# A change to a kernel

A Trainium2 kernel in raw Bass. Each change is traced through the code before it is run; then its result is given, and at the end why.

## The inputs

From the reference program:

~~~python
D_MODEL = 1024
BATCH = 1
SEQ = 256
DEPTH = 2
BLOCK = 128
EPS = 1e-6
NEG = -1e30
MLA_HEADS = 8
MLA_Q_RANK = 256
MLA_KV_RANK = 128
MLA_NOPE = 64
MLA_ROPE = 32
MLA_V = 64
MLA_WIDTH = MLA_HEADS * MLA_V
ROPE_THETA = 10000.0
SWA_HEADS = 8
SWA_KV_HEADS = 2
SWA_GROUP = SWA_HEADS // SWA_KV_HEADS
SWA_HEAD_DIM = 64
SWA_WINDOW = 128
SWA_WIDTH = SWA_HEADS * SWA_HEAD_DIM
SWA_KV_WIDTH = SWA_KV_HEADS * SWA_HEAD_DIM
DIFF_HEADS = 4
DIFF_HEAD_DIM = 64
DIFF_WIDTH = DIFF_HEADS * 2 * DIFF_HEAD_DIM
REL_BUCKETS = 32
REL_MAX_DIST = 128
REL_HEADS = SWA_HEADS + DIFF_HEADS
N_BRANCH = 3
IN_SPLITS = (MLA_Q_RANK, MLA_KV_RANK, MLA_ROPE, MLA_WIDTH,
             SWA_WIDTH, SWA_KV_WIDTH, SWA_KV_WIDTH, SWA_WIDTH,
             DIFF_WIDTH, DIFF_WIDTH, DIFF_WIDTH, DIFF_WIDTH,
             N_BRANCH * D_MODEL)
IN_COLS = sum(IN_SPLITS)
DEPTH_2 = 1
GRID_W = 64
CTX_LEN = 256
NA_HEAD_DIM = 64
N_NA_HEADS = (D_MODEL // 2) // NA_HEAD_DIM
NA_WIN_H = 8
NA_WIN_W = 16
def setup_inputs(seed=0):
    out = dict(first_inputs(seed))
    for name, value in second_inputs(seed + 1).items():
        if name != "x":
            out[name + "_2"] = value
    return out
def setup_inputs(seed=0):
    import zlib
    import numpy as np
    out = dict(_drawn_inputs(seed))
    spreads = {}
    factors = {'g_q': 2.696, 'sink': 8.0, 'g_post2_2': 4.34, 'na_rpb_2': 7.704}
    for name, (base, spread) in spreads.items():
        noise = np.random.default_rng([zlib.crc32(name.encode()), seed]).standard_normal(out[name].shape)
        drawn = base * np.exp(spread * noise) if base else spread * noise
        out[name] = jnp.asarray(drawn.astype(out[name].dtype))
    for name, factor in factors.items():
        out[name] = (out[name] * factor).astype(out[name].dtype)
    return out
~~~

## The kernel

This version passes the check below. Parts that the changes do not touch are left out, as marked.

~~~python
from contextlib import ExitStack
import math
import numpy as np
import concourse.bass as bass
from concourse import mybir
ALU = mybir.AluOpType
ACT = mybir.ActivationFunctionType
F32 = mybir.dt.float32
U32 = mybir.dt.uint32
AX_X = mybir.AxisListType.X
P = 128
D = 1024
# ... lines 13 to 28 left out
NE, CAP, FF = 16, 32, 2752
SLOT = 4 * 512
RING = 6
MRING = 7
def layer_loads():
    loads = []
# ... lines 35 to 61 left out
LOADS = layer_loads()
NLOAD = len(LOADS)
# ... lines 64 to 97 left out
JOBS = layer_jobs()
NJOB = len(JOBS)
BANKS = 3
# ... lines 101 to 124 left out
MOD_LOADS = 8
# ... lines 126 to 150 left out
    kind, h, _ = UNITS[u]
# ... lines 152 to 233 left out
class Signal:
    def __init__(self, sem, per=0, base=0):
        self.sem, self.per, self.base, self.l, self.n = sem, per, base, 0, 0
    def enter(self, l):
        self.l, self.n = l, 0
    def at(self, l, k):
        assert not isinstance(l, int) or l * self.per + k + self.base > 0, "a wait that has nothing to wait for"
        assert isinstance(l, int) or k + self.base > 0, "a wait that may be against zero"
        return l * self.per + k + self.base
    def up(self):
        self.n += 1
        return 1
    def last(self):
        return self.at(self.l, self.n)
# ... lines 248 to 254 left out
def second_loads():
    loads = []
# ... lines 257 to 319 left out
PLACE2 = [((MOD_LOADS + i) % RING, (MOD_LOADS + i) // RING) for i in range(len(LOADS2))]
# ... lines 321 to 333 left out
HALF = 11 * P
LAST = 10 * P
PIECE = [(0, 512), (512, 512), (1024, HALF - 1024)]
GROUP = P // CAP
MROW = 2 * FF
FOURTH, HALVES = [(2 * n, 2 * n + 1) for n in range(4)], [tuple(range(4 * n, 4 * n + 4)) for n in range(2)]
def expert_loads():
    loads, used = [], []
    rows = 0
    for e in range(NE):
        for n in range(8):
            loads.append((e, "both", n) if e == 0 else (e, ("gate", "up")[n % 2], n // 2))
            done = n < 7 if e == 0 else n < 6
            if done and (e == 0 or n % 2 == 0):
                rows += 1
            used.append(("rows", rows) if done else ("gate_up", 3 * e + 3))
        for n in range(5):
            loads.append((e, "down", n))
            rows += n < 3
            used.append(("rows", rows) if n < 3 else ("down", e + 1))
    return loads, used
# ... lines 355 to 366 stand in the diff
FULL = slots_full(MLOADS)
MLOAD_OF = {x: n for n, x in enumerate(MLOADS)}
def blocks_kernel(nc, A, out):
    scr_t5 = nc.dram_tensor("t5_rows", (12, 32, REL), F32, kind="Internal").ap()
    scr_na = nc.dram_tensor("na_rows", (120, 4096), F32, kind="Internal").ap()
    with ExitStack() as ctx:
        arena = ctx.enter_context(nc.sbuf_tensor("arena", [P, 53200], F32))
        psum = ctx.enter_context(nc.psum_tensor("banks", [P, 8, 512], F32))
        def sem(name):
            return ctx.enter_context(nc.semaphore(name))
        mark = [0]
        def take(n, at=None):
# ... lines 379 to 383 left out
        ring = take(RING * SLOT).rearrange("p (s n) -> p s n", s=RING)
# ... lines 385 to 427 left out
        def view(t, a, b):
            return t.rearrange("p (a b) -> p a b", a=a, b=b)
        ident, ones = C("ident"), C("ones")
        xv, xnv = view(x, 2, D), view(xn, 2, D)
# ... lines 432 to 455 left out
        s4 = small[:, 78:82]
# ... lines 457 to 467 left out
        bank = [psum[:, i, :] for i in range(BANKS)]
        SB = [psum[:, 3, :], psum[:, 4, :]]
        TB, OB, MB = psum[:, 5, :], psum[:, 6, :], psum[:, 7, :]
        OBv = view(OB, 2, S)
        ring_full = [sem(f"ring_full{i}") for i in range(RING)]
# ... lines 473 to 527 left out
        def leave(name):
            for s_ in by_engine[name]:
                if s_.per and s_ is not job_done:
                    assert s_.n == s_.per, (s_.sem.name if hasattr(s_.sem, "name") else s_, name, s_.n, s_.per)
# ... lines 532 to 543 left out
        def gate_rows(dve, loads, half, turns, cond, acc, part=range(4)):
            both = [i for i, n in sorted(loads.items()) if n == half]
            if part[0] == 0:
                for i in both:
                    dve.wait_ge(ring_full[(MOD_LOADS + i) % RING], 16 * (turns + (MOD_LOADS + i) // RING + 1))
# ... lines 549 to 577 left out
        def _(sp):
            sp.sem_inc(job_done.sem, NJOB - PRE)
            for s_ in (*bank_read, misc_read, pt_done):
                sp.sem_inc(s_.sem, 1)
            def load(l, i):
                name, r, k, c0, w = LOADS[i]
                s_ = turn_of(l, i) % RING
                sp.dma_start(view(ring[:, s_, 0:k * w], k, w), dram(name, l, r, k, c0, w)).then_inc(ring_full[s_], 16)
            def first_mods(turn, c, half):
                s_ = turn % RING
                src = A["w_mods"][0, 512 * half:512 * half + 512, 512 * c:512 * c + 512]
                sp.dma_start(view(ring[:, s_, :], 4, 512), src.rearrange("(k p) c -> p k c", p=P)).then_inc(ring_full[s_], 16)
            sp.dma_start(xv, A["x"][0].rearrange("(t p) d -> p t d", p=P)).then_inc(x_in, 16)
# ... lines 591 to 594 left out
            sp.wait_ge(job_done.sem, made(0, FIRST_MODS.index(("ada", 0)) - PRE))
            first_mods(MODS_B[1], 1, 1)
            load(0, 1)
            sp.wait_ge(job_done.sem, made(0, FIRST_MODS.index(("ada", 2)) - PRE))
            first_mods(MODS_B[2], 3, 0)
            first_mods(MODS_B[3], 3, 1)
            for l in range(LAYERS):
                for i in range(2 if l == 0 else 0, NLOAD):
                    if l == 0 and i < 8:
                        if turn_of(0, i) - RING in MODS_B:
                            sp.wait_ge(sum_read.sem, sum_read.at(0, MODS_B.index(turn_of(0, i) - RING) + 1))
                        else:
                            sp.wait_ge(part_done.sem, part_done.at(0, 1 if turn_of(0, i) - RING == EARLY[0] else 2))
                    elif i - RING in GATE_LOADS:
                        half_read = gate_read if GATE_LOADS[i - RING] == 1 else gate_sum
                        sp.wait_ge(half_read.sem, half_read.at(l, 2))
                    elif i - RING in KEYS_LOADS:
                        sp.wait_ge(ckv_done.sem, ckv_done.at(l, 1))
                    elif i >= RING:
                        sp.wait_ge(job_done.sem, made(l, LAST_USER[i - RING]))
                    else:
                        sp.wait_ge(job_done.sem, made(l - 1, LAST_USER[i - RING + NLOAD]))
                    load(l, i)
        @block.tensor
        def _(pe):
# ... lines 620 to 635 left out
            for j, (kind, c) in enumerate(FIRST_MODS, -PRE):
                b = bank_of(0, j)
                pe.wait_ge(reader(0, j), free(0, j))
                if kind == "ada":
                    for h in range(2):
                        i = MODS_A[c + h]
                        pe.wait_ge(ring_full[i % RING], 16)
# ... lines 643 to 654 left out
            for l in range(LAYERS):
                enter("pe", l)
                waited = set()
                def slot(i):
                    if i not in waited:
                        waited.add(i)
                        pe.wait_ge(ring_full[turn_of(l, i) % RING], 16 * (turn_of(l, i) // RING + 1))
# ... lines 662 to 674 left out
                def job(j, quarters=WHOLE):
                    kind, n, loads = JOBS[j]
# ... lines 677 to 901 left out
        def _(act):
# ... lines 903 to 925 left out
            for l in range(LAYERS):
# ... lines 927 to 947 left out
                nc.scalar.activation(E[:, 2 * S:3 * S], ckv, ACT.Square, scale=P ** -0.5).then_inc(sq_ready.sem, sq_ready.up())
# ... lines 949 to 982 left out
                def softmax_exp(u):
                    kind, h, c = UNITS[u]
                    act.wait_ge(mx_ready.sem, mx_ready.at(l, u + 1))
                    for t in range(2):
                        src = SB[u % 2][:, t * S:t * S + S] if kind == "mla" else Ev[:, u % 3, t * S:t * S + S]
                        ins = nc.scalar.activation(Ev[:, u % 3, t * S:t * S + S], src, ACT.Exp, bias=nmx[:, u % 3, t:t + 1],
                                                   scale=QK ** -0.5 if kind == "mla" else 1.0,
                                                   accum_out=den[:, u % 3, t:t + 1])
# ... lines 991 to 996 left out
                for t in range(TICKS):
# ... lines 998 to 1021 left out
                    if t - 1 in TURN and UNITS[t - 1][0] == "diff":
# ... lines 1023 to 1027 left out
                        nc.scalar.activation(th[:, 512:512 + S], OBv[:, m % 2, :], ACT.Square, scale=P ** -0.5).then_inc(sq_ready.sem, sq_ready.up())
# ... lines 1029 to 1039 left out
                else:
# ... lines 1041 to 1046 left out
                    for t in range(2):
                        nc.scalar.activation(cxs[:, D * t:D * t + D], cxv[:, t, :], ACT.Square, accum_out=css[:, t:t + 1]).then_inc(cxq.sem, cxq.up())
                for t in range(2):
                    for c in range(2):
# ... lines 1051 to 1053 left out
                        nc.scalar.activation(E[:, 512 * n:512 * n + 512] if n < 3 else th[:, 0:512], bank_of(l, j), ACT.Square,
                                             scale=0.5, accum_out=s4[:, n:n + 1]).then_inc(ysq.sem, ysq.up())
# ... lines 1056 to 1060 left out
                    nc.scalar.activation(xnv[:, t, :], xv[:, t, :], ACT.Square, accum_out=xss[:, t:t + 1]).then_inc(xsq.sem, xsq.up())
# ... lines 1062 to 1066 left out
        def _(pool):
# ... lines 1068 to 1082 left out
            for l in range(LAYERS):
# ... lines 1084 to 1086 left out
                pool.wait_ge(ring_full[at_ % RING], 16 * (at_ // RING + 1))
# ... lines 1088 to 1106 left out
        def _(dve):
# ... lines 1108 to 1117 left out
            def gated(l, t, c, j):
                a = slice(512 * c, 512 * c + 512)
                nc.vector.tensor_tensor(xnv[:, t, a], bank_of(l, j), G1[:, a], ALU.mult).then_inc(reader(l, j), 1)
# ... lines 1121 to 1123 left out
            def x_scale(b, t):
                dve.wait_ge(xrt.sem, xrt.at(b, t + 1))
                nc.vector.tensor_scalar(xnv[:, t, :], xv[:, t, :], xrs[:, t:t + 1], None, ALU.mult).then_inc(xn_ready.sem, xn_ready.up())
# ... lines 1127 to 1157 left out
            for n, turn in enumerate(MODS_B):
                s_, acc = turn % RING, th[:, 512 * (n // 2):512 * (n // 2) + 512]
                dve.wait_ge(ring_full[s_], 16 * (turn // RING + 1))
# ... lines 1161 to 1172 left out
            for l in range(LAYERS):
# ... lines 1174 to 1368 left out
                for t in range(2):
# ... lines 1370 to 1378 left out
                    nc.vector.tensor_tensor(ss[:, t:t + 1], s4[:, 2 * t:2 * t + 1], s4[:, 2 * t + 1:2 * t + 2], ALU.add).then_inc(v_own.sem, v_own.up())
# ... lines 1380 to 1393 left out
        def at(a, n):
            return arena[:, a:a + n]
# ... lines 1396 to 1405 left out
        G2 = take2(D)
# ... lines 1407 to 1440 left out
        msn, rsn = sm2[:, 132:140], sm2[:, 140:148]
# ... lines 1442 to 1446 left out
        assert len(mslot) == MRING and b2 + 3678 + 2 * MROW <= e0 - 162 and e0 + 782 + MROW <= 53200 - 35
# ... lines 1448 to 1453 left out
        OH, xsT, GT = part(MROW, 2 * NE * CAP, 8 * P, 2 * S)
        hidT, = part(a0 + 3 * MROW, 12 * 64)
        assert MROW + 2 * NE * CAP + 8 * P + 2 * S <= a0 and a0 + 3 * MROW + 12 * 64 <= 25600
        hid, mask, count = part(b2 + D, HALF, S, S)
        PA, aff, vals = part(b2 + D + 2048, 2 * S, 2 * NE, CAP)
        affT, affW = part(e0, S, S)
        aff = view(aff, 2, NE)
        own2 = Signal(sem("vector_step_2"))
        nab_in = sem("window_bias_in")
        vec2_in = sem("paired_vectors_in")
        row_done, row_read = Signal(sem("first_rows_2")), Signal(sem("first_rows_copied_2"))
# ... lines 1465 to 1471 stand in the diff
        lbx = Signal(sem("bound_exps"))
        lbs = Signal(sem("bound_shifted"))
        s2, mx2, ex2, pn2 = (Signal(sem(n)) for n in ("scores_2", "maximum_2", "exp_2", "probs_2"))
        t2, pt2, pv2, or2 = (Signal(sem(n)) for n in ("transposed_2", "copied_2", "values_2", "output_copied_2"))
        lf2, cs2, bx2, dx2, qk2 = (Signal(sem(n)) for n in ("forget_keys", "forget_logs", "decay_logs", "decay_exps",
                                                              "decayed"))
# ... lines 1478 to 1489 left out
        L2 = LAYERS
# ... lines 1491 to 1493 left out
        def _(sp):
            for i, (name, r, k, c0, w) in enumerate(LOADS2):
                if i < RING:
                    sp.wait_ge(job_done.sem, made(L2 - 1, LAST_USER[i - RING + NLOAD]))
                elif FREED2[i] in OWN_GATE:
                    half_read = gate_read if OWN_GATE[FREED2[i]] == 1 else gate_sum
                    sp.wait_ge(half_read.sem, half_read.at(L2, 2))
                elif FREED2[i] in LAST_GATE:
                    half_read = gate_read if LAST_GATE[FREED2[i]] == 1 else gate_sum
                    sp.wait_ge(half_read.sem, half_read.at(L2, 4))
                elif FREED2[i] in ROWS_OF:
                    sp.wait_ge(row_done.sem, row_done.at(0, ROWS_OF[FREED2[i]] + 1))
                else:
                    sp.wait_ge(job_done.sem, made(L2, LAST2[FREED2[i]]))
                s_ = PLACE2[i][0]
                src = (dram(name, LAYERS, r, k, c0, w) if name == "mods_now" else
                       A[name][LAYERS + 1 if name == "w_mods" else 0, r:r + k * P, c0:c0 + w].rearrange("(k p) c -> p k c", p=P))
                sp.dma_start(view(ring[:, s_, 0:k * w], k, w), src).then_inc(ring_full[s_], 16)
        @block.tensor
        def _(pe):
            waited = set()
            def slot(i):
                if i not in waited:
                    waited.add(i)
                    pe.wait_ge(ring_full[PLACE2[i][0]], 16 * (L2 * (NLOAD // RING) + PLACE2[i][1] + 1))
                _, _, k, _, w = LOADS2[i]
                return view(ring[:, PLACE2[i][0], 0:k * w], k, w)
            def job(j, quarters=WHOLE):
                kind, n, loads = JOBS2[j]
# ... lines 1523 to 1540 left out
                elif kind in ("gate2", "gate3"):
                    pe.wait_ge(gate_sum.sem, gate_sum.at(L2, n + (1 if kind == "gate2" else 3)))
                    acc = mrow2 if kind == "gate2" else acc2
# ... lines 1544 to 1568 left out
                elif kind in ("nv", "ih", "gh"):
                    lhs = hTv if kind == "gh" or n >= 2 else hcTv
# ... lines 1571 to 1687 left out
            for d in range(2):
                for t in range(2):
                    for h in range(4):
                        mm = pe.matmul(OT[t][:, h * P:h * P + P], AT[:, (2 * d + t) * 512 + h * P:(2 * d + t) * 512 + h * P + P],
                                       Vnv[:, 2 + t, h * P:h * P + P], start=d == 0 and h == 0, stop=False,
                                       skip_group_check=True)
# ... lines 1694 to 1751 left out
        def _(act):
# ... lines 1753 to 1784 left out
            for t in range(TICKS2):
                if t < UNITS2:
                    act.wait_ge(mx2.sem, mx2.at(0, t + 1))
                    nc.scalar.activation(Ev[:, t % 3, :], Ev[:, t % 3, :], ACT.Exp, bias=nm2[:, t % 3:t % 3 + 1],
                                         accum_out=dn2[:, t % 3:t % 3 + 1]).then_inc(ex2.sem, ex2.up())
# ... lines 1790 to 1806 left out
                if t == 4:
# ... lines 1808 to 1811 left out
                    act.dma_start(G2, A["g_post2_2"].to_broadcast([P, D])).then_inc(row3_in, 16)
# ... lines 1813 to 1836 left out
            for h in range(HG_H + 1):
# ... lines 1838 to 1843 left out
                if h < HG_H:
# ... lines 1845 to 1850 left out
                    if h == 0:
                        act.dma_start(view(mrow[:, 512:640], 4, 2 * NE), A["w_router_2"][0].rearrange("(b p j) e -> p b (j e)", p=P, j=2)).then_inc(wr_in, 16)
# ... lines 1853 to 1858 left out
            for t in range(2):
                nc.scalar.activation(th[:, 512 * t:512 * t + 512], OT[t], ACT.Square).then_inc(sq2.sem, sq2.up())
# ... lines 1861 to 1863 left out
            def output_squares(t):
                for c in range(2):
# ... lines 1866 to 1871 left out
                    nc.scalar.activation(E[:, 512 * n:512 * n + 512] if n < 3 else pT[:, 0:512], b, ACT.Square,
                                         accum_out=s4[:, n:n + 1]).then_inc(wsq.sem, wsq.up())
            def x_squares(t):
                act.wait_ge(xd2.sem, xd2.at(0, 2 * t + 2))
                nc.scalar.activation(xnv[:, t, :], xv[:, t, :], ACT.Square, accum_out=ss4[:, t:t + 1]).then_inc(xq2.sem, xq2.up())
# ... lines 1877 to 1881 left out
            def x_scaled(t):
                act.wait_ge(xr2.sem, xr2.at(0, t + 1))
                nc.scalar.activation(xnv[:, t, :], xv[:, t, :], ACT.Copy, scale=rsn[:, 2 + t:3 + t]).then_inc(xs2.sem, xs2.up())
            def router_exp(t):
                act.wait_ge(lg_ready.sem, lg_ready.at(0, t + 1))
                nc.scalar.activation(aff[:, t, :], aff[:, t, :], ACT.Exp, bias=msn[:, 4 + t:5 + t],
                                     accum_out=msn[:, 6 + t:7 + t]).then_inc(ex_ready.sem, ex_ready.up())
# ... lines 1889 to 1899 left out
        def _(pool):
# ... lines 1901 to 1919 left out
            nc.gpsimd.tensor_tensor(rsn[:, 0:4], msn[:, 0:4], half[:, 0:4], ALU.pow).then_inc(rs2.sem, rs2.up())
            pool.wait_ge(ms2.sem, ms2.at(0, 2))
            nc.gpsimd.tensor_tensor(rsn[:, 4:8], msn[:, 4:8], half[:, 0:4], ALU.pow).then_inc(rs2.sem, rs2.up())
            for t in range(2):
                pool.wait_ge(wms.sem, wms.at(0, t + 1))
                nc.gpsimd.tensor_tensor(rsn[:, t:t + 1], msn[:, t:t + 1], half[:, 0:1], ALU.pow).then_inc(wrt.sem, wrt.up())
                pool.wait_ge(xm2.sem, xm2.at(0, t + 1))
                nc.gpsimd.tensor_tensor(rsn[:, 2 + t:3 + t], msn[:, 2 + t:3 + t], half[:, 0:1], ALU.pow).then_inc(xr2.sem, xr2.up())
        @block.vector
        def _(dve):
# ... lines 1930 to 2118 left out
            nc.vector.tensor_tensor(wrs, wr, AB2[:, 8:16].unsqueeze(2).to_broadcast([P, 8, NE]), ALU.mult).then_inc(wr_ready.sem, wr_ready.up())
# ... lines 2120 to 2132 left out
            nc.vector.tensor_copy(bw, TB[:, 0:NE]).then_inc(bw_read.sem, bw_read.up())
            def output_gated(t, c):
# ... lines 2135 to 2137 left out
                nc.vector.tensor_tensor(xnv[:, t, a], b, G1[:, a], ALU.mult).then_inc(gated2.sem, gated2.up())
            def output_mean(t):
                dve.wait_ge(wsq.sem, wsq.at(0, 2 * t + 2))
                nc.vector.tensor_tensor(ss[:, t:t + 1], s4[:, 2 * t:2 * t + 1], s4[:, 2 * t + 1:2 * t + 2], ALU.add).then_inc(own2.sem, own2.up())
# ... lines 2142 to 2156 left out
            def router_maximum(t):
# ... lines 2158 to 2160 left out
                nc.vector.scalar_tensor_tensor(aff[:, t, :], (MB, SB[0])[t][:, 0:NE], rsn[:, 2 + t:3 + t], bw, ALU.mult, ALU.add).then_inc(own2.sem, own2.up())
                dve.wait_ge(own2.sem, own2.last())
                nc.vector.tensor_reduce(msn[:, 4 + t:5 + t], aff[:, t, :], AX_X, ALU.max, negate=True).then_inc(lg_ready.sem, lg_ready.up())
            def router_share(t):
                dve.wait_ge(ex_ready.sem, ex_ready.at(0, t + 1))
                nc.vector.reciprocal(rsn[:, 4 + t:5 + t], msn[:, 6 + t:7 + t]).then_inc(own2.sem, own2.up())
                dve.wait_ge(own2.sem, own2.last())
                nc.vector.tensor_scalar(aff[:, t, :], aff[:, t, :], rsn[:, 4 + t:5 + t], None, ALU.mult).then_inc(aff_ready.sem, aff_ready.up())
# ... lines 2169 to 2183 left out
        Y = G1
        OH = view(OH, 2, NE * CAP)
        xsT, GT, hTv3 = view(xsT, 8, P), view(GT, 2, S), view(hidT, 12, 64)
        acc = [SB[0], SB[1], TB, OB]
        moe_full = [sem(f"expert_slot_full{i}") for i in range(MRING)]
# ... lines 2189 to 2191 left out
        gx_done, gu_done, tt_done, dn_done, sc_done = (Signal(sem(n)) for n in (
            "tokens_gathered", "gate_up_done", "hidden_transposed", "down_done", "scattered"))
        rows_used = Signal(sem("weight_rows_used"))
        xs_ready, hid_ready, gt_ready, yv_ready = (Signal(sem(n)) for n in (
            "gathered_ready", "hidden_ready", "scatter_ready", "y_copied_vector"))
        tha_ready, ht_ready, ya_ready = (Signal(sem(n)) for n in ("expert_tanh", "hidden_copied", "y_copied_scalar"))
        own3 = own2
        tile_done = Signal(sem("output_tile_done"))
# ... lines 2200 to 2205 stand in the diff
                if n == 0:
                    sp.wait_ge(in2.sem, in2.at(0, 2 * HG_H))
                elif n == 3:
                    sp.wait_ge(hg2.sem, hg2.at(0, 2))
                elif n == 4:
                    sp.wait_ge(job_done.sem, made(L2, JOB2["oT", 1]))
                elif n == 5:
                    sp.wait_ge(job_done.sem, made(L2, JOB2["wo2", 3]))
                elif n == 6:
                    sp.wait_ge(wsq.sem, wsq.at(0, 4))
                    sp.wait_ge(routed.sem, routed.at(0, 2))
                elif n >= MRING:
                    reader_of, count_of = USED[n - MRING]
                    used = {"rows": rows_used, "gate_up": gu_done, "down": dn_done}[reader_of]
                    sp.wait_ge(used.sem, used.at(0, count_of))
# ... lines 2221 to 2226 stand in the diff
                    else:
                        for hf in range(2):
# ... lines 2229 to 2235 stand in the diff
                        sp.dma_start(slot[:, 4 * D:5 * D], w_[LAST:HALF, :]).then_inc(moe_full[s_], 16)
                elif kind == "both":
                    for k, name in enumerate(("w_gate_2", "w_up_2")):
                        src = A[name][0, e, 2 * P * (i // 2):2 * P * (i // 2) + 2 * P, :].rearrange("(p k) c -> k p c", k=2)[i % 2]
                        sp.dma_start(mslot[s_][:, FF * k:FF * k + FF], src).then_inc(moe_full[s_], 16)
                else:
                    src = A["w_gate_2" if kind == "gate" else "w_up_2"][0, e, 2 * P * i:2 * P * i + 2 * P, :]
                    sp.dma_start(mslot[s_], src.rearrange("(p k) c -> p (k c)", k=2)).then_inc(moe_full[s_], 16)
            for t in range(2):
                for c in range(2):
                    a = slice(512 * c, 512 * c + 512)
                    sp.wait_ge(fin_x.sem, fin_x.at(0, 2 * t + c + 1))
                    sp.dma_start(out[0, t * P:t * P + P, a], xv[:, t, a]).then_inc(out_done, 16)
            sp.wait_ge(out_done, 64)
        @block.tensor
        def _(pe):
            for t in range(2):
                if t == 1:
                    turn_over(pe, bank[0], 1)
                pe.wait_ge(aff_ready.sem, aff_ready.at(0, t + 1))
                pe.transpose((SB[1], TB)[t][0:NE, 0:P], aff[:, t, :], ident).then_inc(rows_ready.sem, rows_ready.up())
            turn_over(pe, bank[0], 5)
            pe.wait_ge(ranked.sem, ranked.at(0, 1))
            for t in range(2):
                mm = pe.transpose(MB[:, t * NE:t * NE + NE], PA[0:NE, t * P:t * P + P], ident[0:NE, 0:NE])
            mm.then_inc(routed.sem, routed.up())
            def gather(q, groups):
                for n, (to, blocks) in enumerate(groups):
                    if q > 0:
                        copied = ya_ready if n == 0 else yv_ready
                        pe.wait_ge(copied.sem, copied.at(0, GROUP * q))
                    for k, kt in enumerate(blocks):
                        for t in range(2):
                            c = kt // 2 * 2 * P + kt % 2
                            mm = pe.matmul(to[:, k * P:k * P + P], xnv[:, t, c:c + 2 * P - 1:2],
                                           OH[:, t, q * P:q * P + P], start=t == 0, stop=t == 1)
                    mm.then_inc(gx_done.sem, gx_done.up())
            def spread_ranks(e):
# ... lines 2274 to 2277 left out
                pe.matmul(MB, ident[0:NE, e:e + 1].to_broadcast([NE, P]), PA[0:NE, :], start=True, stop=True).then_inc(gt_rows.sem, gt_rows.up())
            def arrived(e, kind, i):
                n = MLOAD_OF[e, kind, i]
                pe.wait_ge(moe_full[n % MRING], FULL[n])
                return mslot[n % MRING]
            def scatter(e):
                pe.wait_ge(ya_ready.sem, ya_ready.at(0, e + 1))
                pe.wait_ge(yv_ready.sem, yv_ready.at(0, e + 1))
                pe.wait_ge(gt_ready.sem, gt_ready.at(0, e + 1))
# ... lines 2287 to 2297 stand in the diff
                    pe.wait_ge(gt_ready.sem, gt_ready.at(0, e + 1))
                if e > 0 or pc > 0:
                    pe.wait_ge(ht_ready.sem, ht_ready.at(0, 3 * e + pc))
                for j in range(4 * pc, min(4 * pc + 4, 11)):
                    k = 4 if j < 8 else 2
                    c0 = j // k * k * P + j % k
                    c = slice(c0, c0 + k * P - k + 1, k) if j < 10 else slice(LAST, HALF)
# ... lines 2305 to 2307 left out
            for e in range(NE):
                q, e4 = divmod(e, GROUP)
                if e4 == 0:
                    pe.wait_ge(oh_ready.sem, oh_ready.at(0, 1 if q == 0 else 2))
                    if q == 0:
                        pe.wait_ge(xs2.sem, xs2.at(0, 2))
                        gather(0, [(acc[n], FOURTH[n]) for n in range(2)])
                    else:
                        gather(q, [(bank[n], HALVES[n]) for n in range(2)])
                        pe.wait_ge(xs_ready.sem, xs_ready.at(0, 2 * q + 4))
                else:
                    pe.wait_ge(ya_ready.sem, ya_ready.at(0, e))
                    pe.wait_ge(yv_ready.sem, yv_ready.at(0, e))
                for kt in range(8):
# ... lines 2322 to 2331 left out
                    for pc, (c0, w) in enumerate(PIECE):
                        for g in range(4):
                            c = (g % 2) * HALF + c0
                            w_ = min(w, FF - 64 - c)
                            mm = pe.matmul(bank[pc][32 * g:32 * g + 32, 0:w_], xsT[:, kt, CAP * e4:CAP * e4 + CAP],
                                           (wg if g < 2 else wu)[:, c:c + w_], start=kt == 0, stop=kt == 7)
                        for g in (1, 3):
                            if pc == 2:
                                mm = pe.matmul(bank[pc][32 * g:32 * g + 32, LAST - c0:w], xsT[:, kt, CAP * e4:CAP * e4 + CAP],
                                               (wg if g < 2 else wu)[:, FF - 64:FF].unsqueeze(2).to_broadcast([P, 64, 2]),
                                               start=False, stop=kt == 7, skip_group_check=True)
# ... lines 2343 to 2346 left out
                    if kt == 0 and e > 0:
                        scatter(e - 1)
# ... lines 2349 to 2352 left out
                started, n, total = set(), 0, 22
                for pr in range(5):
                    if e == NE - 1 and pr >= 3:
                        turn_over(pe, bank[2], pr - 2)
                    before, here = (here if pr else None), arrived(e, "down", pr)
                    if pr < 4:
                        hf, b = divmod(pr, 2)
                        tiles = [(4 * b + k, hf, here[:, D * k:D * k + D]) for k in range(4)]
                    else:
# ... lines 2362 to 2383 stand in the diff
                for pc, (c0, w) in enumerate(PIECE):
                    act.wait_ge(gu_done.sem, gu_done.at(0, 3 * e + pc + 1))
                    nc.scalar.activation(hid[0:64, c0:c0 + w], bank[pc][0:64, 0:w], ACT.Tanh, scale=0.5).then_inc(tha_ready.sem, tha_ready.up())
                for pc, (c0, w) in enumerate(PIECE):
                    act.wait_ge(tt_done.sem, tt_done.at(0, 3 * e + pc + 1))
                    if pc < 2:
                        ins = nc.scalar.copy(hTv3[:, 4 * pc:4 * pc + 4, :], view(MB, 4, P)[:, :, 0:64])
                    else:
                        nc.scalar.copy(hTv3[:, 8:10, :], view(MB, 4, P)[:, 0:2, 0:64])
                        nc.scalar.copy(hTv3[:, 10, 0:32], MB[:, 2 * P:2 * P + 32])
                        for k, outp in enumerate((hTv3[:, 10, 32:64], hTv3[:, 11, 0:32])):
                            ins = nc.scalar.activation(outp, MB[:, 2 * P + 32:2 * P + 64], ACT.Copy, scale=C("turn")[:, k:k + 1])
                    ins.then_inc(ht_ready.sem, ht_ready.up())
                act.wait_ge(dn_done.sem, dn_done.at(0, e + 1))
                if e > 0:
# ... lines 2399 to 2407 stand in the diff
                pool.wait_ge(fin_m.sem, fin_m.at(0, t + 1))
                nc.gpsimd.tensor_tensor(rsn[:, t:t + 1], msn[:, t:t + 1], C("half")[:, 0:1], ALU.pow).then_inc(fin_p.sem, fin_p.up())
        @block.vector
        def _(dve):
            cur, nxt, other = PA[0:NE, S:2 * S], affT[0:NE, :], affW[0:NE, :]
            for t in range(2):
                dve.wait_ge(rows_ready.sem, rows_ready.at(0, t + 1))
                nc.vector.tensor_copy(cur[:, t * P:t * P + P], (SB[1], TB)[t][0:NE, 0:P]).then_inc(aff_copied.sem, aff_copied.up())
            dve.wait_ge(aff_copied.sem, aff_copied.last())
            for r in range(CAP // 8):
                a = slice(8 * r, 8 * r + 8)
                nc.vector.max(vals[0:NE, a], cur).then_inc(own2.sem, own2.up())
                dve.wait_ge(own2.sem, own2.last())
                nc.vector.match_replace(nxt, vals[0:NE, a], cur, -1.0).then_inc(own2.sem, own2.up())
                dve.wait_ge(own2.sem, own2.last())
                cur, nxt, other = nxt, other, nxt
            nc.vector.tensor_scalar(mask[0:NE, :], cur, 0.0, None, ALU.is_lt).then_inc(own2.sem, own2.up())
            dve.wait_ge(own2.sem, own2.last())
            nc.vector.tensor_tensor_scan(count[0:NE, :], ones[0:NE, 0:1].to_broadcast([NE, S]), mask[0:NE, :], 0.0,
                                         ALU.mult, ALU.add).then_inc(own2.sem, own2.up())
            dve.wait_ge(own2.sem, own2.last())
            nc.vector.tensor_tensor(PA[0:NE, 0:S], mask[0:NE, :], count[0:NE, :], ALU.mult).then_inc(ranked.sem, ranked.up())
            dve.wait_ge(routed.sem, routed.at(0, 3))
            for first, last in ((0, GROUP), (GROUP, NE)):
                n = last - first
                for t in range(2):
                    ins = nc.vector.tensor_tensor(view(OH[:, t, CAP * first:CAP * last], n, CAP),
                                                  C("order").unsqueeze(1).to_broadcast([P, n, CAP]),
                                                  MB[:, t * NE + first:t * NE + last].unsqueeze(2).to_broadcast([P, n, CAP]), ALU.is_equal)
                ins.then_inc(oh_ready.sem, oh_ready.up())
            for e in range(NE):
                q, e4 = divmod(e, GROUP)
                if e4 == 0:
                    for n, blocks in enumerate(FOURTH if q == 0 else HALVES):
                        dve.wait_ge(gx_done.sem, gx_done.at(0, n + 1 if q == 0 else 2 * q + n + 3))
                        for k, kt in enumerate(blocks):
                            ins = nc.vector.tensor_scalar(xsT[:, kt, :], (acc if q == 0 else bank)[n][:, k * P:k * P + P],
                                                          AB2[:, 8 + kt:9 + kt], AB2[:, kt:kt + 1], ALU.mult, ALU.add)
                        ins.then_inc(xs_ready.sem, xs_ready.up())
                if e >= 2:
                    dve.wait_ge(sc_done.sem, sc_done.at(0, e - 1))
                dve.wait_ge(gt_rows.sem, gt_rows.at(0, e + 1))
                nc.vector.tensor_copy(affW, MB[:, S:2 * S]).then_inc(own3.sem, own3.up())
                dve.wait_ge(own3.sem, own3.last())
                nc.vector.scalar_tensor_tensor(GT[:, e % 2, :], MB[:, 0:S], C("slot"), affW, ALU.is_equal, ALU.mult).then_inc(gt_ready.sem, gt_ready.up())
                for pc, (c0, w) in enumerate(PIECE):
                    dve.wait_ge(tha_ready.sem, tha_ready.at(0, 3 * e + pc + 1))
                    h_ = hid[0:64, c0:c0 + w]
                    nc.vector.scalar_tensor_tensor(h_, h_, 1.0, bank[pc][0:64, 0:w], ALU.add, ALU.mult).then_inc(own3.sem, own3.up())
# ... lines 2457 to 2481 stand in the diff
        return a.reshape(-1, P).T
    def rows(a):
        return np.broadcast_to(a.reshape(1, -1), (P, a.size))
    arrays = {}
    for name in ("x", "b_ada", "g_post", "w_in", "w_uq", "w_ukv", "w_o_mla", "w_o_swa", "w_o_diff", "w_out",
                 "ctx_2", "b_mod_2", "g_post1_2", "g_post2_2", "w_in_2", "w_out_2", "w_router_2",
# ... lines 2488 to 2523 left out
~~~

## The check

Each version is built for the chip and then run in the instruction-level simulator with its race detector on. The run must end, and the outputs must be finite and agree with the reference within bounds. A version can fail by a data race, a semaphore race, a deadlock, NaN or inf, wrong values, a read of memory that it has not written, or a refusal by the build. The simulator fills memory that was never written with NaN and refuses most reads of bytes that still belong to an earlier tile.

## Change 1, to the kernel above

~~~diff
--- before.py
+++ after.py
@@ -355,12 +355,12 @@
 def slots_full(loads):
     total, full = [0] * MRING, []
     for n, (_, kind, i) in enumerate(loads):
-        total[n % MRING] += 16 * PARTS(kind, i)
+        total[n % MRING] += 16 * PARTS(loads[n][0], kind, i)
         full.append(total[n % MRING])
     return full
-def PARTS(kind, i):
+def PARTS(e, kind, i):
     if kind == "down":
-        return DOWN_PARTS[i]
+        return 2 if e == NE - 1 and i == 4 else DOWN_PARTS[i]
     return 2 if kind == "both" else 1
 DOWN_PARTS = (1, 1, 1, 2, 3)
 MLOADS, USED = expert_loads()
@@ -1465,7 +1465,6 @@
         wo_done = Signal(sem("first_tile_output_2"))
         row3_in, wr_in = sem("gate_rows_3_in"), sem("router_weights_in")
         sq2, ms2, rs2 = Signal(sem("squares_2")), Signal(sem("mean_square_2")), Signal(sem("inverse_root_2"))
-        xn2 = Signal(sem("normalised_2"))
         cols2 = Signal(sem("modulation_columns_2"))
         turned2 = Signal(sem("rotated_2"))
         gated2 = Signal(sem("output_gated_2"))
@@ -2200,6 +2199,9 @@
         fin_m, fin_x = Signal(wms.sem, base=2), Signal(gated2.sem, base=4)
         fin_a, fin_v, fin_p = Signal(wsq.sem, base=4), own2, Signal(wrt.sem, base=2)
         out_done = sem("output_written")
+        fin_w = Signal(sem("output_weighed"))
+        LAST_LOAD = MLOAD_OF[NE - 1, "down", 4]
+        last_full = [(moe_full[(LAST_LOAD + 1 + c) % MRING], FULL[LAST_LOAD + 1 + c - MRING] + 16) for c in range(2)]
         @block.sync
         def _(sp):
             for n, (e, kind, i) in enumerate(MLOADS):
@@ -2221,6 +2223,17 @@
                 s_ = n % MRING
                 if kind == "down":
                     w_, slot = A["w_down_2"][0, e], mslot[s_]
+                    if e == NE - 1 and i == 3:
+                        sp.dma_start(slot[:, 4 * D:4 * D + 512],
+                                     w_[FF - 64:FF, :].rearrange("r (h c) -> (r h) c", h=2)).then_inc(moe_full[s_], 16)
+                    if e == NE - 1 and i == 4:
+                        sp.dma_start(slot[:, 4 * D:5 * D], w_[LAST:HALF, :]).then_inc(moe_full[s_], 16)
+                        sp.dma_start(slot[:, 0:2 * D], w_[8 * P:10 * P, :].rearrange("(p k) c -> p (k c)", k=2)).then_inc(moe_full[s_], 16)
+                        rows_ = w_[HALF + 8 * P:HALF + 10 * P, :].rearrange("(p k) c -> p k c", k=2)
+                        for c in range(2):
+                            a = slice(512 * c, 512 * c + 512)
+                            sp.dma_start(view(slot[:, 2 * D:4 * D], 2, D)[:, :, a], rows_[:, :, a]).then_inc(last_full[c][0], 16)
+                        continue
                     if i < 4:
                         r0 = i // 2 * HALF + 4 * P * (i % 2)
                         sp.dma_start(slot[:, 0:4 * D], w_[r0:r0 + 4 * P, :].rearrange("(p k) c -> p (k c)", k=4)).then_inc(moe_full[s_], 16)
@@ -2229,7 +2242,7 @@
                             r0 = hf * HALF + 8 * P
                             sp.dma_start(slot[:, 2 * D * hf:2 * D * hf + 2 * D],
                                          w_[r0:r0 + 2 * P, :].rearrange("(p k) c -> p (k c)", k=2)).then_inc(moe_full[s_], 16)
-                    if i == 3:
+                    if e < NE - 1 and i == 3:
                         sp.dma_start(slot[:, 4 * D:4 * D + 512],
                                      w_[FF - 64:FF, :].rearrange("r (h c) -> (r h) c", h=2)).then_inc(moe_full[s_], 16)
                     elif i == 4:
@@ -2287,11 +2300,32 @@
                 for t in range(2):
                     for c in range(2):
                         mm = pe.matmul(acc[2 * t + c], GT[:, e % 2, t * P:t * P + P], Y[:, 512 * c:512 * c + 512],
-                                       start=e == 0, stop=e == NE - 1, skip_group_check=True)
-                        if e == NE - 1:
-                            mm.then_inc(tile_done.sem, tile_done.up())
-                if e < NE - 1:
-                    mm.then_inc(sc_done.sem, sc_done.up())
+                                       start=e == 0, stop=False, skip_group_check=True)
+                mm.then_inc(sc_done.sem, sc_done.up())
+            def last_scatter():
+                e = NE - 1
+                pe.wait_ge(gt_ready.sem, gt_ready.at(0, e + 1))
+                for c in range(2):
+                    copied = (ya_ready, yv_ready)[c]
+                    pe.wait_ge(copied.sem, copied.at(0, e + 1))
+                    for t in range(2):
+                        pe.matmul(acc[2 * t + c], GT[:, e % 2, t * P:t * P + P], Y[:, 512 * c:512 * c + 512],
+                                  start=False, stop=True, skip_group_check=True).then_inc(tile_done.sem, tile_done.up())
+            def last_rows(before, here):
+                lo, hi = here[:, 4 * D:5 * D], before[:, 4 * D:4 * D + 512]
+                for c in range(2):
+                    a = slice(512 * c, 512 * c + 512)
+                    for g, (w_, lhs) in enumerate((
+                            (here[:, 0:D][:, a], hTv3[:, 8, 0:32]), (here[:, D:2 * D][:, a], hTv3[:, 9, 0:32]),
+                            (lo[:, a], hTv3[:, 10, 0:32]), (hi, (hTv3[:, 10, 32:64], hTv3[:, 11, 0:32])[c]))):
+                        pe.matmul(bank[c][32 * g:32 * g + 32, :], lhs, w_, start=False, stop=g // 2 != c)
+                for c in range(2):
+                    pe.wait_ge(*last_full[c])
+                    for k in range(2):
+                        g = 2 * c + k
+                        mm = pe.matmul(bank[c][32 * g:32 * g + 32, :], hTv3[:, 8 + k, 32:64],
+                                       here[:, (2 + k) * D + 512 * c:(2 + k) * D + 512 * c + 512], start=False, stop=True)
+                    mm.then_inc(dn_done.sem, dn_done.up())
             def turn(e, pc):
                 pe.wait_ge(hid_ready.sem, hid_ready.at(0, 3 * e + pc + 1))
                 if pc == 0:
@@ -2362,22 +2396,28 @@
                         tiles = [(8 + k % 2, k // 2, here[:, D * k:D * k + D]) for k in range(4)]
                     if pr in (0, 1, 4):
                         pe.wait_ge(ht_ready.sem, ht_ready.at(0, 3 * e + (1, 2, 0, 0, 3)[pr]))
+                    if e == NE - 1 and pr == 4:
+                        last_rows(before, here)
+                        continue
                     for c in range(2):
                         for k, (j, hf, w_) in enumerate(tiles):
                             g = (n + k) % 4
                             mm = pe.matmul(bank[c][32 * g:32 * g + 32, :], hTv3[:, j, 32 * hf:32 * hf + 32],
-                                           w_[:, 512 * c:512 * c + 512], start=(g, c) not in started, stop=n + k + 4 >= total)
+                                           w_[:, 512 * c:512 * c + 512], start=(g, c) not in started,
+                                           stop=e < NE - 1 and n + k + 4 >= total)
                             started.add((g, c))
                     n += len(tiles)
                     if pr < 3:
                         mm.then_inc(rows_used.sem, rows_used.up())
+                if e == NE - 1:
+                    last_scatter()
+                    break
                 lo, hi = here[:, 4 * D:5 * D], before[:, 4 * D:4 * D + 512]
                 for c in range(2):
                     pe.matmul(bank[c][0:32, :], hTv3[:, 10, 0:32], lo[:, 512 * c:512 * c + 512], start=False, stop=True)
                     mm = pe.matmul(bank[c][32:64, :], (hTv3[:, 10, 32:64], hTv3[:, 11, 0:32])[c], hi,
                                    start=False, stop=True)
                 mm.then_inc(dn_done.sem, dn_done.up())
-            scatter(NE - 1)
         @block.scalar
         def _(act):
             for e in range(NE):
@@ -2399,9 +2439,9 @@
                     act.wait_ge(sc_done.sem, sc_done.at(0, e))
                 nc.scalar.copy(Y[:, 0:512], bank[0]).then_inc(ya_ready.sem, ya_ready.up())
             scratch = (OH[:, 0, :], OH[:, 1, :], xsT[:, 0:4, :].rearrange("p a b -> p (a b)"), xsT[:, 4:8, :].rearrange("p a b -> p (a b)"))
-            for n in range(4):
+            for n, i in enumerate((0, 2, 1, 3)):
                 act.wait_ge(tile_done.sem, tile_done.at(0, n + 1))
-                nc.scalar.activation(scratch[n], acc[n], ACT.Square, accum_out=s4[:, n:n + 1]).then_inc(fin_a.sem, fin_a.up())
+                nc.scalar.activation(scratch[i], acc[i], ACT.Square, accum_out=s4[:, i:i + 1]).then_inc(fin_a.sem, fin_a.up())
         @block.gpsimd
         def _(pool):
             for t in range(2):
@@ -2457,25 +2497,32 @@
                     dve.wait_ge(own3.sem, own3.last())
                     nc.vector.scalar_tensor_tensor(h_, bank[pc][64:P, 0:w], 0.5, h_,
                                                    ALU.mult, ALU.mult).then_inc(hid_ready.sem, hid_ready.up())
-                dve.wait_ge(dn_done.sem, dn_done.at(0, e + 1))
+                dve.wait_ge(dn_done.sem, dn_done.at(0, e + 1 + (e == NE - 1)))
                 if e > 0:
                     dve.wait_ge(sc_done.sem, sc_done.at(0, e))
                 nc.vector.tensor_copy(Y[:, 512:D], bank[1]).then_inc(yv_ready.sem, yv_ready.up())
-            for t in range(2):
-                dve.wait_ge(fin_a.sem, fin_a.at(0, 2 * t + 2))
+            def weighed(t, c, n):
+                a = slice(512 * c, 512 * c + 512)
+                dve.wait_ge(tile_done.sem, tile_done.at(0, n))
+                nc.vector.tensor_tensor(xnv[:, t, a], acc[2 * t + c], G2[:, a], ALU.mult).then_inc(fin_w.sem, fin_w.up())
+            def mean(t):
+                dve.wait_ge(fin_a.sem, fin_a.at(0, 3 + t))
                 nc.vector.tensor_tensor(ss[:, t:t + 1], s4[:, 2 * t:2 * t + 1], s4[:, 2 * t + 1:2 * t + 2], ALU.add).then_inc(fin_v.sem, fin_v.up())
                 dve.wait_ge(fin_v.sem, fin_v.last())
                 nc.vector.tensor_scalar(msn[:, t:t + 1], ss[:, t:t + 1], 1.0 / D, EPS, ALU.mult, ALU.add).then_inc(fin_m.sem, fin_m.up())
+            weighed(0, 0, 1)
+            weighed(1, 0, 2)
+            weighed(0, 1, 3)
+            mean(0)
+            weighed(1, 1, 4)
+            mean(1)
             for t in range(2):
                 dve.wait_ge(fin_p.sem, fin_p.at(0, t + 1))
                 for c in range(2):
                     a = slice(512 * c, 512 * c + 512)
-                    nc.vector.scalar_tensor_tensor(xnv[:, t, a], acc[2 * t + c], rsn[:, t:t + 1], G2[:, a],
-                                                   ALU.mult, ALU.mult).then_inc(fin_v.sem, fin_v.up())
-                for c in range(2):
-                    a = slice(512 * c, 512 * c + 512)
-                    dve.wait_ge(fin_v.sem, fin_v.at(0, fin_v.n - 1 + c))
-                    nc.vector.tensor_tensor(xv[:, t, a], xv[:, t, a], xnv[:, t, a], ALU.add).then_inc(fin_x.sem, fin_x.up())
+                    dve.wait_ge(fin_w.sem, fin_w.at(0, (1, 3, 2, 4)[2 * t + c]))
+                    nc.vector.scalar_tensor_tensor(xv[:, t, a], xnv[:, t, a], rsn[:, t:t + 1], xv[:, t, a],
+                                                   ALU.mult, ALU.add).then_inc(fin_x.sem, fin_x.up())
 def lay_out(inputs):
     f = {k: np.asarray(v) for k, v in inputs.items()}
     def cols(a):
~~~

### Trace

1. The diff, in order:
   - `PARTS` takes `e`; the (15, down, 4) load counts 2 parts on its slot semaphore.
   - `xn2` is removed.
   - `fin_w`, `LAST_LOAD` and `last_full` are added; `last_full` borrows two `moe_full` semaphores.
   - SP: for e = 15, load down 3 issues its tail piece first; load down 4 issues two pieces on its own semaphore and two on `last_full`.
   - PE: `scatter` always increments `sc_done`; `last_scatter` and `last_rows` are new; e = 15 breaks out of the loop.
   - ACT: the final squares run in bank order 0, 2, 1, 3.
   - DVE: waits `dn_done` one higher for e = 15; `weighed` reads `acc` after `tile_done`; `mean` and the final add are rearranged.

2. Load numbers. Each expert has 8 gate/up loads and 5 down loads, so 13, and 208 in all. Expert 15 starts at 195: gate/up are 195 to 202, down are 203 to 207. `LAST_LOAD` = 207, slot 207 % 7 = 4. `last_full[0]` is `moe_full[208 % 7]` = `moe_full[5]` with `FULL[201] + 16`. `last_full[1]` is `moe_full[6]` with `FULL[202] + 16`. Loads 201 and 202 are gate 3 and up 3 of expert 15. They are the last loads counted on slots 5 and 6, so the target totals are right.

3. Part counts. Load 206 (down 3) has its tail and its body: 2 parts, as `DOWN_PARTS[3]`. Load 207 puts `slot[:, 4 * D:5 * D]` and `slot[:, 0:2 * D]` on `moe_full[4]`: 2 parts, as `PARTS` says. The `continue` skips the old issue. The counts agree.

4. Are the borrowed increments ordered with PE's waits for 201 and 202? SP's gate before 207 is `USED[n - MRING]` = `USED[200]`. Entry 200 is expert 15, n = 5 (up 2). There `done` is `n < 6`, true, so it is `("rows", rows)`. Row count: expert 0 gives 7 + 3 = 10, experts 1 to 14 give 6 each, 84, expert 15 gives 3 by n = 4, so 97. SP waits for `rows_used` at 97.

5. What does 97 prove? It says that the rows of loads 199 and 200 have been used, the third gate/up pair. It says nothing about 201 and 202: `USED[201]` and `USED[202]` are `("gate_up", 48)`, which SP never waits for, as no load 208 exists. PE reads gate 3 and up 3 through `arrived`, which does `pe.wait_ge(moe_full[n % MRING], FULL[n])`, so `moe_full[5] >= FULL[201]` and `moe_full[6] >= FULL[202]`. They belong to the fourth pair, after the third pair's last use. The lines that call `arrived` in the kt loop are left out, but the data cannot be used for that pair under any other printed guard.

6. By hand: let F = `FULL[201]`. Before load 201 lands, `moe_full[5]` stands at F - 16. Load 201 was issued six loads before 207, and may still be in flight when `rows_used` reaches 97. SP then issues the four pieces of 207 without another wait; the third adds 16 to `moe_full[5]`. If some of its engine completions arrive before all of 201's, the value F can be made of both, and PE passes its wait with part of gate 3 not landed. The same holds for `moe_full[6]` with load 202.

7. Does the common SP queue close this? The Trainium skill, on DMA bandwidth and descriptors, says that completion is not FIFO per issuing engine, and warns that two DMAs in flight sharing one semaphore can pass the earlier wait before the earlier one has landed. Per-engine strong ordering does not close it when engines progress differently. In the old code the next increment on a slot's semaphore followed the use of its earlier contents, so waits and increments were ordered. Here that link is missing.

8. `last_rows` arithmetic. Bank c first gets column groups 0 to 3 from rows 8, 9, `lo`, `hi`, with `stop=g // 2 != c`, leaving groups 2c and 2c + 1 open. The second loop closes g = 2c + k with `hTv3[:, 8 + k, 32:64]` and columns 512c of slot row `(2 + k) * D`. Both halves of j = 8, 9 are covered for both banks. `dn_done` goes to 16 after bank 0 and 17 after bank 1. ACT reads bank 0 at 16, DVE reads bank 1 at `e + 1 + 1` = 17. This holds.

9. `sc_done`. `scatter(14)` raises it to 15; both Y copies of expert 15 wait for 15. `last_scatter` waits `ya_ready` 16 for c = 0 and `yv_ready` 16 for c = 1. `tile_done` then goes 1, 2, 3, 4 for acc 0, 2, 1, 3, as ACT's order has it. No cycle shows.

10. The final reads. DVE `weighed(0, 0, 1)` waits only `tile_done` 1 and reads `acc[0]`, which is `SB[0]`, bank 3. ACT after the same `tile_done` 1 runs Square on `acc[0]`. The removed `dve.wait_ge(fin_a.sem, ...)` had put DVE's reads behind ACT's. Now nothing orders them, for all four banks. The Trainium skill's PSUM page counts ScalarE read with VectorE read on one bank and quadrant as a collision. This is a second fault, met after expert 15 has ended.

11. The rest of the tail. `mean(0)` waits `fin_a` 3, covering acc 0, 2, 1; `mean(1)` waits 4. The `fin_w` values for (t, c) are 1, 3, 2, 4, matching the calls. The result x + weighed × rs is unchanged in value. `xnv` is last read by PE for the gather of expert 12, well before. One semaphore goes and one comes.

12. Weighing. Two faults stand: the borrowed `moe_full[5]` and `moe_full[6]` increments, unordered with the waits for loads 201 and 202, and the ACT/DVE bank sharing at the end. The first is met earlier, in expert 15's last gate/up pair, and is a wait that different increments can meet. The forecast is a semaphore race, with the PSUM bank conflict the next likeliest.

Verdict before the run: it fails with a semaphore race (chance of passing: 12 in 100).

### Result

The version failed with a semaphore race.

~~~text
SemaphoreRace: SP (I-7024) increments semaphore 232:expert_slot_full5 from 608 to 624 and is not ordered after PE (I-10241)'s wait for it >= 608, which can be met by SP (I-7009) (incremented it to 608) and also by this update: on hardware the wait may pass after either.
~~~

## Trying a fix

Steps 4 to 6 found it: semaphore 232 is `moe_full[5]`, PE's 608 is `FULL[201]`, and 608 to 624 is load 207's borrowed piece. `moe_full[6]` with load 202 has the same slip. SP must first see expert 15's `gu_done`. Step 10's ACT/DVE bank sharing is mended as well.

~~~diff
--- before.py
+++ after.py
@@ -2231,4 +2231,5 @@
                         sp.dma_start(slot[:, 0:2 * D], w_[8 * P:10 * P, :].rearrange("(p k) c -> p (k c)", k=2)).then_inc(moe_full[s_], 16)
                         rows_ = w_[HALF + 8 * P:HALF + 10 * P, :].rearrange("(p k) c -> p k c", k=2)
+                        sp.wait_ge(gu_done.sem, gu_done.at(0, 3 * e + 3))
                         for c in range(2):
                             a = slice(512 * c, 512 * c + 512)
@@ -2504,5 +2505,5 @@
             def weighed(t, c, n):
                 a = slice(512 * c, 512 * c + 512)
-                dve.wait_ge(tile_done.sem, tile_done.at(0, n))
+                dve.wait_ge(fin_a.sem, fin_a.at(0, n))
                 nc.vector.tensor_tensor(xnv[:, t, a], acc[2 * t + c], G2[:, a], ALU.mult).then_inc(fin_w.sem, fin_w.up())
             def mean(t):
~~~

`gu_done` at 48 follows PE's waits for loads 201 and 202, so both borrowed increments are ordered after them. Gate and up need no load beyond 202, so no cycle forms. `fin_a` counts acc 0, 2, 1, 3, as `weighed` does, and parts the PSUM readers. No semaphore or space is added. The remaining risk is a fault in the new tail that the first one hid. Chance of passing: 83 in 100.

The patched version passed the check.

The check no longer finds the borrowed increments unordered. That `gu_done` at 48 follows PE's waits for loads 201 and 202 rests on left-out lines, those that call `arrived` in the kt loop and those that raise `gu_done`. The patched version was not run on a chip. The patch cures the fault but orders more than needed: the last two pieces land in free bytes of slot 4, yet wait for all of expert 15's gate/up products. SP need not see `gu_done`: a wait of SP for `moe_full[5]` at `FULL[201]` and for `moe_full[6]` at `FULL[202]`, each before the piece that adds to that semaphore, would order the borrowed increments after the counted ones. That version was not run. The `fin_a` hunk was not tested alone. The printed code shows no third place to mend.

## Why change 1 failed

An increment that a wait did not count is safe when it is ordered after the wait or after the increments that the wait counted. The borrowed pieces had neither order. Before the change, each reuse of a slot waited for the earlier load's reader, and no load 208 or 209 touched slots 5 and 6 again.

The trace in hindsight. Steps 4 to 6 decided it, and they hold. Step 5 leaned on left-out lines for the calls of `arrived`, and the message confirms PE's wait. Step 6's mixing of completions rests on the skill page, which reports it from a test program on trn2; no chip run of this kernel is shown. The message says nothing of step 10's second fault, `weighed` on DVE reading `acc` beside ACT's Square, and no run shows whether the check would refuse it. The patched version waits for `fin_a.at(0, n)` there, which follows ACT's read of the same bank.

To carry over. When a new DMA borrows another slot's semaphore, check that each new increment is ordered after every consumer's wait on the earlier total, or after the increments which that total counts. A progress count for one load says nothing about the later loads that are read after the instruction that raises it.
